# A change to a kernel

A Trainium2 kernel in raw Bass. Each change is traced through the code before it is run; then its result is given, and at the end why.

## The inputs

From the reference program:

~~~python
D_MODEL = 1024
BATCH = 1
SEQ = 2048
DEPTH = 1
DEC_BATCH = 8
DEC_SEQ = 4
PAST_LEN = 8192
PAGE_SIZE = 128
N_MIXERS = 4
D_BRANCH = D_MODEL // N_MIXERS
HEAD_DIM = 64
N_HEADS_A = D_BRANCH // HEAD_DIM
N_HEADS_B = D_BRANCH // HEAD_DIM
LORA_W = 64
LORA_A = 64
B_SHIFT_W = 3 * D_BRANCH + LORA_W + LORA_A
RWKV_SPLITS = (D_BRANCH, 2 * D_BRANCH, 3 * D_BRANCH, 3 * D_BRANCH + LORA_W)
POOL_WINDOWS = (2, 4, 8, 16)
N_POOL_GROUPS = len(POOL_WINDOWS)
POOL_GROUP_DIM = D_BRANCH // N_POOL_GROUPS
POOL_BUF = max(POOL_WINDOWS) - 1
CONV_WIDTH = 31
CONV_BUF = CONV_WIDTH - 1
Q_BLOCK = 128
IN_SIZES = (D_BRANCH, D_BRANCH, D_BRANCH, N_HEADS_A, D_BRANCH,
            B_SHIFT_W, D_BRANCH,
            D_BRANCH, D_BRANCH,
            2 * D_BRANCH, D_BRANCH)
D_IN = sum(IN_SIZES)
D_MIX = N_MIXERS * D_BRANCH
RMS_EPS = 1e-6
LN_EPS = 1e-5
GN_EPS = 64e-5
ATTN_SCALE = HEAD_DIM ** -0.5
kernel_name = 'hymba_fox_rwkv7_pool_conformer_step'
~~~

The reference program's inputs, by name, type and shape:

~~~text
x_prompt: float32 [1, 2048, 1024]
x_sample: float32 [8, 4, 1024]
cache_k: float32 [640, 1, 128, 4, 64]
cache_v: float32 [640, 1, 128, 4, 64]
cache_logf: float32 [640, 1, 128, 4]
state_wkv: float32 [8, 1, 4, 64, 64]
state_shift: float32 [8, 1, 896]
state_pool: float32 [8, 1, 15, 256]
state_conv: float32 [8, 1, 30, 256]
page_table: int32 [8, 64]
norm_g: float32 [1, 1024]
w_in: float32 [1, 1024, 3460]
fox_bf: float32 [1, 4]
rw_mu: float32 [1, 896]
rw_w0: float32 [1, 256]
rw_wup: float32 [1, 64, 256]
rw_a0: float32 [1, 256]
rw_aup: float32 [1, 64, 256]
rw_kk: float32 [1, 256]
rw_ka: float32 [1, 256]
rw_rk: float32 [1, 4, 64]
rw_gn_g: float32 [1, 256]
rw_gn_b: float32 [1, 256]
pool_w: float32 [1, 4, 64, 64]
pool_scale: float32 [1, 256]
conv_w: float32 [1, 31, 256]
conv_b: float32 [1, 256]
ln_g: float32 [1, 256]
ln_b: float32 [1, 256]
pw_out: float32 [1, 256, 256]
w_out: float32 [1, 1024, 1024]
final_norm_g: float32 [1024]
~~~

## The kernel

This version passes the check below. Parts that the changes do not touch are left out, as marked.

~~~python
import concourse.bass as bass
from concourse import mybir
from contextlib import ExitStack, contextmanager
F32 = mybir.dt.float32
BF16 = mybir.dt.bfloat16
I32 = mybir.dt.int32
ALU = mybir.AluOpType
ACT = mybir.ActivationFunctionType
AX = mybir.AxisListType
P = 128
D_MODEL, SEQ, DEC_BATCH, DEC_SEQ = 1024, 2048, 8, 4
SMP = DEC_BATCH * DEC_SEQ
T_ALL = SEQ + SMP
KT = D_MODEL // P
TT = SEQ // P
# ... lines 16 to 20 left out
UC0, U1D, U2D, GC0, R0, K0, V0, WA, GD0, KA, QA, GA, GB0 = 0, 2, 4, 6, 8, 10, 12, 14, 15, 17, 19, 21, 23
N_SLOTS = len(SLOT_COLS)
COL_VF, VF = 512, 260
X_SEEN = (32, 16, 16, 16, 32)
MIX_A, MIX_B, MIX_C, MIX_D = 0, 2, 4, 6
# ... lines 26 to 38 left out
PAGE, N_PAGES = 128, 64
# ... lines 40 to 44 left out
CH = 64
# ... lines 46 to 48 left out
PARS = 2 * NROW + 15 + 240 + 480 + 56
class Chain:
    def __init__(self, eng, sem):
        self.eng, self.sem, self.base, self.n = eng, sem, 0, 0
# ... lines 53 to 69 left out
def build(nc, I, O):
    ctx = ExitStack()
    with ctx:
# ... lines 73 to 75 left out
        def sem(name):
            return ctx.enter_context(nc.semaphore(name))
        zsD = nc.dram_tensor("zsD", [DEC_SEQ, 2, DEC_BATCH * P], F32, kind="Internal").ap()
        ncD = nc.dram_tensor("ncD", [4, SEQ], F32, kind="Internal").ap()
        zT = nc.dram_tensor("zT", [N_SLOTS, P, T_ALL], F32, kind="Internal").ap()
        psum = ctx.enter_context(nc.psum_tensor("psum", [P, 8, 512], F32))
        mixT = nc.dram_tensor("mixT", [8, P, T_ALL], F32, kind="Internal").ap()
# ... lines 83 to 89 left out
        pwo = sb("pwo", [P, 2, 256])
        lora = sb("lora", [P, 2, 256])
# ... lines 92 to 98 left out
        pars = sb("pars", [P, PARS])
# ... lines 100 to 104 left out
        HT = KT * T_ALL
        ARENA = 26200
        big = sb("big", [P, HT + ARENA])
        def area(off, *shape):
            n = 1
            for d in shape:
                n *= d
            a = big[:, off:off + n]
            assert off + n <= HT + ARENA
            if len(shape) == 2:
                a = a.rearrange("p (a b) -> p a b", a=shape[0])
            if len(shape) == 3:
                a = a.rearrange("p (a b c) -> p a b c", a=shape[0], b=shape[1])
            return a
# ... lines 119 to 156 left out
        x_in = [sem(f"x_in{c}") for c in range(CHUNKS)]
# ... lines 158 to 164 left out
        vf_evac = sem("vf_evac")
# ... lines 166 to 172 left out
        z_stored = [sem("z_stored0"), sem("z_stored1")]
        dve_chain = sem("dve_chain")
        consts_in = sem("consts_in")
        c_in = sem("c_in")
        d_in = sem("d_in")
        pooled_ready = sem("pooled_ready")
        gc_in = sem("gc_in")
        gates = sem("gates")
        glu_ready = sem("glu_ready")
        conv_done = sem("conv_done")
        gd_in = sem("gd_in")
        small_mm = sem("small_mm")
        small_read = sem("small_read")
# ... lines 186 to 207 left out
        st_stored = sem("st_stored")
# ... lines 209 to 212 left out
                return 10 + 2 * (g - 9)
            return 20 + g - 19
# ... lines 215 to 221 stand in the diff
        def blocks(j):
            return j // 8 + 1
        def width(j, c):
            return min(512, P * (j // 2 + 1) - 512 * c)
        first_block = [sum(blocks(x) for x in range(j)) for j in range(len(ITEMS) + 1)]
# ... lines 227 to 237 left out
        lo = area(HT + 25306, TT + 1, 4)
# ... lines 239 to 249 left out
        ck_in = [sem("ck_in0"), sem("ck_in1")]
# ... lines 251 to 253 left out
        nl_ready = sem("nl_ready")
# ... lines 255 to 260 left out
        ga_in = sem("ga_in")
        f_pad = sem("f_pad")
        s_mm = sem("s_mm")
        s_max = sem("s_max")
        p_ready = sem("p_ready")
        p_tr = sem("p_tr")
        pT_ready = sem("pT_ready")
        o_mm = sem("o_mm")
        s_read = sem("s_read")
        scaled = sem("scaled")
        o_read = sem("o_read")
        mixa_stored = sem("mixa_stored")
        RHO, ALP, KTI, BTI, VAL = 0, 2, 4, 6, 8
        PW, NPAIR = 2 * P, TT // 2
        rin = area(0, 2, 10, PW)
        def part(base, off, *shape):
            n = 1
# ... lines 278 to 333 left out
        gn_sq_ready = sem("gn_sq_ready")
        gn_pre = sem("gn_pre")
# ... lines 336 to 346 stand in the diff
        sel4 = aux[0:4, 66:98]
        ones_a = area(HT + 25768, P)
        s_new = area(HT + 25896, SMP)
        m33 = area(HT + 25928, KSTEPS + 1)
# ... lines 351 to 365 left out
        gate_s = sb("gate_s", [P, 2, SMP])
        pidx = sb("pidx", [P, DEC_BATCH * DT], I32)
# ... lines 368 to 374 stand in the diff
        v_in = [sem(f"v_in{n}") for n in range(NSLOT)]
        sc_mm = sem("sc_mm")
        sc_read = sem("sc_read")
        qbd_ready = sem("qbd_ready")
        pids_in = sem("pids_in")
# ... lines 380 to 382 left out
        D0 = {n: per_pair[old] * NPAIR for n, old in again.items()}
# ... lines 384 to 398 left out
        def _(sp):
            def x_load(c):
                sp.dma_start(hT[:, :, c * CW:(c + 1) * CW], I['xT'][c]).then_inc(x_in[c], 16)
            def weights(n):
                if n >= 3:
                    sp.wait_ge(z_mm, max(10, 5 * (n - 1)))
                sp.dma_start(wbuf[:, n % 2], I['w_slots'][n]).then_inc(w_in[n % 2], 16)
            xp = I['x_prompt'][0]
            xs = I['x_sample'].rearrange("b t d -> (b t) d")
            sp.dma_start(hT[:, 0:4, 0:CW], I['xT'][0][:, 0:4, :]).then_inc(x_in[0], 16)
# ... lines 409 to 413 left out
            sp.dma_start(w_third, I['w_slots'][2]).then_inc(x_in[CHUNKS - 1], 16)
            for n in range(3, 7):
                weights(n)
            sp.dma_start(pidx[:, :], I['v_index']).then_inc(rows_in, 16)
            sp.dma_start(lidx[:, :], I['logf_index']).then_inc(rows_in, 16)
# ... lines 419 to 423 left out
            sp.dma_start(wvf, I['w_vf']).then_inc(pars_in, 16)
            sp.dma_start(dmask, I['diag_mask']).then_inc(rows_in, 16)
            sp.dma_start(rw_masks, I['rw_masks']).then_inc(rows_in, 16)
            sp.dma_start(bf_b, I['fox_bf'].to_broadcast([P, 4])).then_inc(rows_in, 16)
            sp.dma_start(aux[:, :], I['aux']).then_inc(rows_in, 16)
            sp.wait_ge(v_spread, 16 * DEC_SEQ)
            sp.dma_start(s_wkv[0], I['state_T']).then_inc(s_in, 16)
            for i in range(DEC_SEQ):
                sp.dma_start(v_row[i], zsD[i].unsqueeze(1).to_broadcast([2, 64, 1024])).then_inc(x_in[i], 16)
            for u in range(2):
                sp.wait_ge(z_stored[u], 16 * (11 - u))
            for t in range(2):
                sp.dma_start(qT_s[:, t, :], zT[QA + t][:, SEQ:T_ALL]).then_inc(a_in, 16)
                sp.dma_start(kT_s[:, t, :], zT[KA + t][:, SEQ:T_ALL]).then_inc(a_in, 16)
            sp.wait_ge(s_done, 1)
            sp.dma_start(O['wkvT_sample'], s_wkv[0]).then_inc(wkv_stored, 16)
            sp.wait_ge(wkv_stored, 16)
# ... lines 441 to 497 stand in the diff
            sp.wait_ge(sc_mm, KSTEPS)
            sp.wait_ge(wkv_copied, 1)
            sp.dma_start(O['wkv_prompt'][0, 0].rearrange("h v k -> v h k"), wkv_o[:, :].rearrange("p (h k) -> p h k", h=4)).then_inc(wkv_stored, 16)
            for t in range(2):
                sp.dma_start(g_rkk[:, t, :], rkk[t]).then_inc(gn_in, 16)
                sp.dma_start(g_v[:, t, :], rkv[4 + t]).then_inc(gn_in, 16)
                sp.wait_ge(z_stored[1 - t], 16 * (12 + t))
                sp.dma_start(gate_b[:, t, :], zT[GB0 + t]).then_inc(gn_in, 16)
            def out_weights(e):
                sp.dma_start(wo[e], I['w_out'][0, e * P:(e + 1) * P, :]).then_inc(wo_in, 16)
            for e in range(4):
                out_weights(e)
            def mix_load(T, n=P):
                u, c = T % 2, T * P
                if T < TT:
# ... lines 513 to 518 stand in the diff
                out_weights(e)
            sp.wait_ge(wkv_stored, 32)
# ... lines 521 to 525 left out
            sp.dma_start(gf[:, :], I['final_norm_g'].unsqueeze(0).to_broadcast([P, D_MODEL])).then_inc(pids_in, 16)
            def y_out(rows, u, n=P):
                sp.dma_start(rows, yb[0:n, u, :]).then_inc(kv_stored[u], 16)
            yp = O['y_prompt'][0]
# ... lines 530 to 551 left out
        def _(pool):
# ... lines 553 to 562 left out
            g.memset(lora[:], 0.0).then_inc(made, 1)
# ... lines 564 to 566 left out
            for q in range(4):
                t, h = q // 2, q % 2
                pool.dma_start(pw_diag[h * 64:h * 64 + 64, t, h * 64:h * 64 + 64], I['pool_w'][0, q]).then_inc(consts_in, 16)
            pool.dma_start(pwo[:, :, :], I['pw_out'][0].rearrange("(t p) o -> p t o", p=P)).then_inc(consts_in, 16)
            pool.dma_start(lora[0:64, 0, :], I['rw_wup'][0]).then_inc(consts_in, 16)
            pool.dma_start(lora[64:P, 1, :], I['rw_aup'][0]).then_inc(consts_in, 16)
# ... lines 573 to 579 left out
            def z_ready(slot):
                pool.wait_ge(z_stored[slot % 2], 16 * (slot // 2 + 1))
            def load_ext(dst, slot, buf, width, s):
                z_ready(slot)
                pool.dma_start(dst[:, buf:buf + SEQ], zT[slot][:, 0:SEQ]).then_inc(s, 16)
                pool.dma_start(history(dst, buf + SEQ, width)[:, :, buf:buf + DEC_SEQ], samples(zT[slot])).then_inc(s, 16)
# ... lines 586 to 589 left out
            for t in range(2):
                z_ready(U2D + t)
                pool.dma_start(u2d[:, t, :], zT[U2D + t]).then_inc(d_in, 16)
            pool.wait_ge(glu_ready, 6)
            for t in range(2):
                pool.dma_start(O['poolE'][t], ext_c[:, t, SEQ:POOL_EXT]).then_inc(out_stored, 16)
                pool.dma_start(O['convE'][t], ext_d[:, t, SEQ:CONV_EXT]).then_inc(out_stored, 16)
            pool.wait_ge(pooled_ready, 2)
            for t in range(2):
                z_ready(GC0 + t)
                pool.dma_start(gate_c[:, t, :], zT[GC0 + t]).then_inc(gc_in, 16)
            pool.wait_ge(small_read, reads_through(9))
            for t in range(2):
                pool.dma_start(mixT[MIX_C + t], pooled[:, t, :]).then_inc(mix_stored, 16)
# ... lines 604 to 614 left out
            for t in range(2):
                z_ready(GD0 + t)
                pool.dma_start(gate_d[:, t, :], zT[GD0 + t]).then_inc(gd_in, 16)
            pool.wait_ge(small_read, reads_through(29))
            for t in range(2):
                pool.dma_start(mixT[MIX_D + t], conv[:, t, :]).then_inc(mix_stored, 16)
# ... lines 621 to 651 left out
        def _(pe):
# ... lines 653 to 737 left out
            def value_rows(n):
# ... lines 739 to 743 left out
                else:
                    pe.wait_ge(vf_evac, n - CHUNKS + 1)
# ... lines 746 to 780 left out
            def turn_forget(first):
                if first:
                    pe.wait_ge(made, IDENT)
                    pe.wait_ge(vf_evac, TT + 1)
                    pe.wait_ge(nl_ready, 1)
# ... lines 786 to 826 left out
            def scores(j, c):
                i, pr = ITEMS[j]
# ... lines 829 to 848 left out
            def values(j, c):
                pr = ITEMS[j][1]
# ... lines 851 to 856 stand in the diff
                                                probsT[h][:, k * P:(k + 1) * P], start=(k == 0), stop=(k == j // 2),
# ... lines 858 to 863 stand in the diff
                for c in todo[0:2]:
                    scores(j + 1, c)
                if j > 0:
                    values(j - 1, blocks(j - 1) - 1)
                for c in range(blocks(j)):
                    turn(j, c)
                    if c == 0:
                        for x in todo[2:]:
# ... lines 872 to 877 stand in the diff
            G = ((0, 1), (2, 3))
            XB, SB_, OB = (4, 5), 6, 6
            def mm(out, l, r, start=True, stop=True):
                return nc.tensor.matmul(out, l, r, start=start, stop=stop, skip_group_check=True)
            def rwkv_pair(i, u, first):
# ... lines 883 to 979 left out
                def local(s):
                    at('tr', s + 1)
                    at('q', s + 1)
                    for t in range(2):
                        for n in range(2):
                            for hh in range(2):
                                for c in range(2):
                                    h = 2 * t + hh
                                    last = mm(psum[halves[hh], G[s][c], t * CH:(t + 1) * CH], tok[s][halves[c], 1, hc[h]] if n == 0 else sol[s][halves[c], h, CH:P],
# ... lines 989 to 995 stand in the diff
                tail(0)
                grams(1)
                tail(1)
                keys(0)
# ... lines 1000 to 1004 left out
                square(1, 0)
# ... lines 1006 to 1017 stand in the diff
                queries(1)
# ... lines 1019 to 1021 left out
            def carry(i, before, j):
# ... lines 1023 to 1026 left out
                if j < 4:
# ... lines 1028 to 1037 left out
                    for t in range(2):
                        for hh in range(2):
                            last = mm(psum[halves[hh], SB_, t * CH:(t + 1) * CH], trans[s][halves[hh], 2 * t + c, :], state[halves[hh], u * 4 + j, t * CH:(t + 1) * CH])
# ... lines 1041 to 1044 left out
                for s in range(2):
                    for t in range(2):
                        for c in range(2):
                            for hh in range(2):
# ... lines 1049 to 1068 stand in the diff
                rwkv_pair(i, 0, False)
                rwkv_pair(i, 1, False)
            for j in range(5):
                carry(NPAIR // 2, -1, j)
            pe.wait_ge(sc_read, KSTEPS)
            for ct in range(4):
                mm(psum[32 * ct:32 * ct + 32, 7, 0:SMP], sel4, nc_s[:, :], True, False)
            for n in range(4):
                e, pr = n // 2, n % 2
                for ct in range(4):
                    b = 2 * ct + e
                    last = mm(psum[32 * ct:32 * ct + 32, 7, 0:SMP], qbd[:, pr, b * 32:(b + 1) * 32], kT_s[:, pr, :], False, n == 3)
            last.then_inc(D['new_mm'], 1)
            pe.wait_ge(R['st'], 8 * NPAIR)
# ... lines 1083 to 1179 left out
        def _(act):
            act.dma_start(hT[:, 4:8, 0:CW], I['xT'][0][:, 4:8, :]).then_inc(x_in[0], 16)
# ... lines 1182 to 1215 left out
            def a_(out, in_, f, s, **kw):
                nc.scalar.activation(out, in_, f, **kw).then_inc(s, 1)
# ... lines 1218 to 1287 left out
            for n in range(19, 24):
                for c in range(CHUNKS):
# ... lines 1290 to 1294 left out
                    if n == 22 and c == 1:
# ... lines 1296 to 1299 left out
                        for i in range(DEC_SEQ):
                            act.dma_start(zsD[i].rearrange("h (b x) -> b h x", x=P), pars[i:SMP:DEC_SEQ, 339:595].rearrange("b (h x) -> b h x", h=2)).then_inc(v_spread, 16)
# ... lines 1302 to 1317 left out
            def soft(j, h):
                n = P * (j // 2 + 1)
                if h == 0:
                    act.wait_ge(s_max, j + 1)
                a_(rows_[j % 2][h][:, 0:n], rows_[j % 2][h][:, 0:n], ACT.Exp, p_ready, bias=nb[:, j % 2, h:h + 1], accum_out=lsum[:, j % 2, h:h + 1])
# ... lines 1323 to 1327 left out
                    act.wait_ge(p_tr, 2 * b + h + 1)
                    nc.scalar.copy(probsT[h][:, c * 512:c * 512 + width(j, c)], psum[:, 4 + h, 0:width(j, c)]).then_inc(pT_ready, 1)
# ... lines 1330 to 1338 stand in the diff
                    if more and c == min(1, blocks(j) - 1):
                        soft(j + 1, 0)
# ... lines 1341 to 1400 left out
            def probs_turned(blk):
                act.wait_ge(D['pT_tr'], D0['pT_tr'] + blk + 1)
                for hf in range(2):
                    x = blk * 1024 + hf * 512
                    nc.scalar.copy(scores_[:, x:x + 512], psum[:, 6 + hf, :]).then_inc(D['pT'], 1)
# ... lines 1406 to 1436 left out
        def _(dve):
            ch = Chain(dve, dve_chain)
            v = nc.vector
            dve.wait_ge(x_in[0], 32)
# ... lines 1441 to 1527 left out
            for n in range(7):
# ... lines 1529 to 1536 left out
                v.scalar_tensor_tensor(o[:, 0:SHIFT_EXT - 1], o[:, 0:SHIFT_EXT - 1], par7[:, 8 + n:9 + n],
                                       e[:, 1:SHIFT_EXT], ALU.mult, ALU.add).then_inc(sh_done, 1)
# ... lines 1539 to 1604 left out
            v.memset(vtok[:, TT, 256:VF], 0.0).then_inc(f_pad, 1)
# ... lines 1606 to 1609 left out
            for i in range(DEC_SEQ):
                dve.wait_ge(x_in[i], X_SEEN[i] + 16)
# ... lines 1612 to 1626 left out
            dve.wait_ge(vf_evac, TT + 1)
            v.tensor_tensor(lx, vtok[:, :, 256:VF], bf_b.unsqueeze(1).to_broadcast([P, TT + 1, 4]), ALU.add).then_inc(f_pre, 1)
# ... lines 1629 to 1631 left out
            v.tensor_tensor(lx, la, lx, ALU.subtract).then_inc(nl_ready, 1)
            dve.wait_ge(nl_ready, 1)
            v.tensor_scalar(lo, lx, -1.0, None, ALU.mult).then_inc(nl_ready, 1)
            dve.wait_ge(made, ONES_A)
            for n in range(4):
                if n in (0, 3):
                    dve.wait_ge(f_tr, n // 3 + 1)
                ch.link(v.tensor_tensor_scan(nc_[:, n * 512:(n + 1) * 512], ones_a[0:4, 0:1].to_broadcast([4, 512]), psum[0:4, 5 + n % 3, :],
                                             0.0 if n == 0 else nc_[:, n * 512 - 1:n * 512], ALU.mult, ALU.add))
# ... lines 1641 to 1644 left out
            for i in range(1, DEC_SEQ):
                ch.link(v.tensor_tensor(samples(nc_)[:, :, i], samples(nc_)[:, :, i - 1], fs[:, :, i], ALU.add))
            v.tensor_copy(nc_s[:, :], nc_[:, SEQ:T_ALL]).then_inc(f_copied, 1)
            dve.wait_ge(f_copied, 2)
            dve.sem_inc(nc_ready, 1)
            def diagonal(j):
# ... lines 1651 to 1657 stand in the diff
                b, w, last = first_block[j] + c, width(j, c), c == blocks(j) - 1
                if c == 0 and j == 1:
                    for u in range(2):
                        dve.wait_ge(z_stored[u], 16 * (13 - u))
# ... lines 1662 to 1664 left out
                for h in range(2):
                    row, bank = rows_[j % 2][h][:, c * 512:c * 512 + w], psum[:, 2 * (b % 2) + h, 0:w]
# ... lines 1667 to 1679 left out
            def negate(j):
# ... lines 1681 to 1687 left out
                v.tensor_scalar(nb[:, j % 2, :], mxd[:, j % 2, :], -1.0, None, ALU.mult).then_inc(s_max, 1)
            def scale_rows(j):
                dve.wait_ge(p_ready, 2 * j + 2)
                ch.link(v.reciprocal(linv[:, j % 2, :], lsum[:, j % 2, :]))
                for h in range(2):
# ... lines 1693 to 1703 stand in the diff
                    ch.link(v.memset(scores_[:, 0:1], 0.0))
                x = 1 + n * 1024
                ch.link(v.tensor_tensor_scan(scores_[:, x:x + 1024], ones_a[:, 0:1].to_broadcast([P, 1024]), scores_[:, x:x + 1024],
                                             0.0 if n == 0 else scores_[:, x - 1:x], ALU.mult, ALU.add))
            def decode_queries():
                ch.link(v.memset(qbd[:, :, :], 0.0))
                for h in range(4):
                    pr, hs = h // 2, slice((h % 2) * CH, (h % 2) * CH + CH)
                    to = qbd[hs, pr, :].rearrange("p (c e x) -> p c e x", c=4, e=2)
                    of = qT_s[hs, pr, :].rearrange("p (c e q) -> p c e q", c=4, e=2)
                    for e in range(2):
                        x = e * 16 + h * 4
                        ch.mark(v.tensor_copy(to[:, :, e, x:x + 4], of[:, :, e, :]))
                ch.join()
                dve.sem_inc(qbd_ready, 1)
            dve.wait_ge(ck_in[0], 16)
            for j in range(-1, len(ITEMS)):
                if j + 1 < len(ITEMS):
                    diagonal(j + 1)
                    for c in range(blocks(j + 1)):
# ... lines 1724 to 1742 stand in the diff
                def at(n, k, back=False):
                    if back and first:
# ... lines 1745 to 1747 left out
                def heads4(bank):
                    return psum[:, bank, 0:256].rearrange("p (h c) -> p h c", h=4)
                def masked_m():
                    at('gm_mm', 1)
                    at('sq_mm', 10, back=True)
                    for s in range(2):
                        v.tensor_tensor(mpow[s][:, 0].rearrange("p (t b) c -> p b t c", b=2), psum[:, XB[0]:XB[1] + 1, s * P:(s + 1) * P].rearrange("p b (t c) -> p b t c", t=2),
                                        mask_m[:, :].unsqueeze(1).unsqueeze(1).to_broadcast([P, 2, 2, CH]), ALU.mult).then_inc(R['gm'], 1)
                def masked(s):
                    at('gram', s + 1)
                    at('o1_mm', s + 1, back=True)
                    for b in range(2):
                        v.tensor_tensor(gmx[s][:, b::2, 0:4, :].rearrange("p t (n a) c -> p t n (a c)", n=2), psum[:, G[s][b], :].rearrange("p (t n c) -> p t n c", t=2, n=2),
                                        mask[:, :, :].rearrange("p a c -> p (a c)").unsqueeze(1).unsqueeze(1).to_broadcast([P, 2, 2, P]), ALU.mult).then_inc(R['gb'], 1)
                def first_inverse(s):
                    at('gb', 2 * s + 2)
                    at('x_mm', s + 1, back=True)
                    v.tensor_tensor(tinv[s][:, 0], gmx[s][:, :, 1, :], id64[:, :].unsqueeze(1).to_broadcast([P, 4, CH]), ALU.add).then_inc(R['tt0'], 1)
# ... lines 1766 to 1768 left out
                def inverse(s, l):
# ... lines 1770 to 1774 left out
                    v.tensor_tensor(tinv[s][:, l % 2], tinv[s][:, (l - 1) % 2], heads4(XB[s]), ALU.add).then_inc(R['tt'], 1)
# ... lines 1776 to 1784 left out
                def increments():
                    at('d_mm', 1)
                    at('pcur', 1)
                    v.tensor_tensor(d_st[:, :, :].rearrange("p c (n k) -> p c n k", n=4), psum[:, XB[0]:XB[1] + 1, 0:256].rearrange("p c (n k) -> p c n k", n=4),
                                    pcur[:, :, :].unsqueeze(3).to_broadcast([P, 2, 4, CH]), ALU.mult).then_inc(R['d'], 1)
                tail = (lambda j: None) if first else (lambda j: carry(i, u - 1, j))
                masked_m()
                tail(0)
                masked(0)
# ... lines 1794 to 1814 stand in the diff
                    queries(s)
                increments()
            def carry(i, before, j):
# ... lines 1818 to 1821 left out
                if j < 4:
# ... lines 1823 to 1825 left out
                    to = u * 4 + j + 1 if j < 3 else (1 - u) * 4
                    for t in range(2):
                        ts, c, n = slice(t * CH, (t + 1) * CH), j % 2, j // 2 * 2 + t
                        v.scalar_tensor_tensor(state[:, to, ts], psum[:, SB_, ts], pcur[:, c, n:n + 1], d_st[:, c, n * CH:(n + 1) * CH], ALU.mult, ALU.add).then_inc(R['st'], 1)
                    return
# ... lines 1831 to 1837 stand in the diff
                                    o_loc[s][:, :, :], ALU.add).then_inc(R['o'], 1)
            rwkv_pair(0, 0, True)
            rwkv_pair(0, 1, False)
            for i in range(1, NPAIR // 2):
                rwkv_pair(i, 0, False)
                rwkv_pair(i, 1, False)
            for j in range(5):
                carry(NPAIR // 2, -1, j)
# ... lines 1846 to 1850 left out
            dve.wait_ge(sc_read, KSTEPS)
# ... lines 1852 to 1854 left out
            for g, (t, cs) in enumerate(pieces):
                dve.wait_ge(gn_mm, g + 1)
                v.scalar_tensor_tensor(o_rw[:, t, cs], psum[:, g % 4, 0:CW], -1.0 / 64, o_rw[:, t, cs], ALU.mult, ALU.add).then_inc(gn_read, 1)
# ... lines 1858 to 1865 left out
            for c in range(CHUNKS):
# ... lines 1867 to 1874 left out
                for t in range(2):
                    v.scalar_tensor_tensor(o_rw[:, t, cs], o_rw[:, t, cs], par[:, t, PGB:PGB + 1], gate_b[:, t, cs], ALU.add, ALU.mult).then_inc(mixb_ready, 1)
# ... lines 1877 to 1892 left out
            dve.wait_ge(pids_in, 32)
            def residual(T, n=P):
# ... lines 1895 to 1898 left out
                v.tensor_tensor(row, row, psum[0:n, 2 * u:2 * u + 2, :].rearrange("p a b -> p (a b)"), ALU.add).then_inc(D['y_sum'], 1)
# ... lines 1900 to 1914 left out
            for T in range(TT):
                residual(T)
                if T == TT - 1:
                    final(T)
                    keep_values(DEC_BATCH - 1)
                    outputs_of(DEC_BATCH - 1)
                else:
# ... lines 1922 to 1928 stand in the diff
            final(TT, SMP)
OUTS = [('y_prompt', (1, 2048, 1024)), ('y_sample', (8, 4, 1024)),
        ('kT', (2, 128, 2080)), ('v_prompt', (1, 1, 2048, 4, 64)), ('logf_prompt', (1, 1, 2048, 4)),
        ('wkv_prompt', (1, 1, 4, 64, 64)), ('v_sample', (8, 1, 4, 4, 64)), ('logf_sample', (8, 1, 4, 4)),
        ('wkvT_sample', (128, 1024)), ('shiftE', (7, 128, 1 + SMP)), ('poolE', (2, 128, POOL_BUF + DEC_BATCH * POOL_S)),
        ('convE', (2, 128, CONV_BUF + DEC_BATCH * CONV_S))]
RESULTS = ('y_prompt', 'y_sample', 'k_prompt', 'v_prompt', 'logf_prompt', 'wkv_prompt', 'shift_prompt', 'pool_prompt', 'conv_prompt',
           'k_sample', 'v_sample', 'logf_sample', 'wkv_sample', 'shift_sample', 'pool_sample', 'conv_sample')
def kernel(**inputs):
# ... lines 1938 to 1941 left out
    arrays, I = {}, {}
    given = dict(inputs)
    keys = np.asarray(given.pop('cache_k'))[:, 0, ::-1].reshape(-1, PAGE, 2, 2, 64)
# ... lines 1945 to 1971 left out
    pages = np.asarray(given.pop('page_table')).astype(np.int32)
# ... lines 1973 to 1976 left out
    for name, a in given.items():
        a = np.ascontiguousarray(a)
        arrays["in_" + name] = a
        I[name] = nc.dram_tensor("in_" + name, a.shape, mybir.dt.from_np(a.dtype), kind="ExternalInput").ap()
    O = {n: nc.dram_tensor("out_" + n, s, F32, kind="ExternalOutput").ap() for n, s in OUTS}
# ... lines 1982 to 1986 left out
    keys = np.ascontiguousarray(out['kT'].reshape(256, T_ALL).T)
# ... lines 1988 to 1996 left out
~~~

## The check

Each version is built for the chip and then run in the instruction-level simulator with its race detector on. The run must end, and the outputs must be finite and agree with the reference within bounds. A version can fail by a data race, a semaphore race, a deadlock, NaN or inf, wrong values, a read of memory that it has not written, or a refusal by the build. The simulator fills memory that was never written with NaN and refuses most reads of bytes that still belong to an earlier tile.

## Change 1, to the kernel above

~~~diff
--- before.py
+++ after.py
@@ -215,7 +215,7 @@
         kq = area(HT + 13010, 2, 2, T_ALL)
         wvf = area(HT + 21330, KT, VF)
         vtok = area(HT + 8590, TT + 1, VF)
-        gate_a = area(12480, 2, T_ALL)
+        gate_a = [pars[:, 99 + n * P:99 + (n + 1) * P] for n in range(4)]
         rows_ = [[area(h * SEQ, SEQ) for h in range(2)], [zst[:, h, 0:SEQ] for h in range(2)]]
         probsT = (wbuf[:, :, :, :].rearrange("p a b c -> p (a b c)"), area(10240, SEQ))
         ITEMS = [(i, pr) for i in range(TT) for pr in range(2)]
@@ -336,11 +336,16 @@
         gn_root = sem("gn_root")
         mixb_ready = sem("mixb_ready")
         NSLOT, NRING, KSTEPS = 4, 3, 32
+        KEYS_AT = (6, 8, 10, 12, 14, 16, 18, 20, 22, 24, 25, 26, 27, 28, 29, 30)
+        SUMS_AT = (3, 11, 17, 19, 21, 23, 25, 27)
+        KEARLY = len(KEYS_AT)
+        KPAIR = (KSTEPS - KEARLY) // NPAIR
         scores_ = area(HT, 8193)
         k_ring = [x.rearrange("p (b i r c) -> p b i r c", b=DEC_BATCH, i=2, r=2)
                   for x in (area(HT + 17448, 4096), area(HT + 21544, 4096), zst[:, :, :].rearrange("p a b -> p (a b)")[:, 0:4096])]
         v_slot = area(HT + 17448, NSLOT, KV_ROW)
-        qbd = area(HT + 13010, 2, DEC_BATCH * 32)
+        qbd = lora
+        k_early = area(12480, 4096).rearrange("p (b i r c) -> p b i r c", b=DEC_BATCH, i=2, r=2)
         aux = area(HT + 25640, P)
         head_of, flip_of = aux[:, 0:1], aux[:, 1:2]
         nmask, sel = aux[:, 2:34], aux[:, 34:66].rearrange("p (e x) -> p e x", e=2)
@@ -368,7 +373,9 @@
         lidx = sb("lidx", [P, N_PAGES], I32)
         pidf = sb("pidf", [P, DEC_BATCH * DT])
         lidf = sb("lidf", [P, N_PAGES])
-        pids = area(HT + 14216, DEC_BATCH * N_PAGES)[0:1].bitcast(I32)
+        pids = pwo[0:1, :, :].rearrange("p t o -> p (t o)").bitcast(I32)
+        gate_in = [(x_in[n], X_SEEN[n] + 16) for n in range(4)]
+        k_early_in, K_EARLY0 = x_in[4], X_SEEN[4]
         idx_ready = sem("idx_ready")
         lf_in = sem("lf_in")
         k_in = [sem(f"k_in{n}") for n in range(NRING)]
@@ -441,57 +448,78 @@
             for t in range(2):
                 for m, first in ((0, KA), (1, QA)):
                     sp.dma_start(kq[:, m, t, :], zT[first + t]).then_inc(kq_in, 16)
+            sp.dma_start(pids[:, :], I['page_order'].rearrange("t b -> (t b)").unsqueeze(0)).then_inc(pids_in, 16)
+            def gate_load(j):
+                i, pr = ITEMS[j]
+                sp.dma_start(gate_a[j % 4], zT[GA + pr][:, i * P:(i + 1) * P]).then_inc(gate_in[j % 4][0], 16)
+            def gate_store(j):
+                i, pr = ITEMS[j]
+                sp.wait_ge(o_read, j + 1)
+                sp.dma_start(mixT[MIX_A + pr][:, i * P:(i + 1) * P], gate_a[j % 4]).then_inc(mixa_stored, 16)
+                if j + 3 < len(ITEMS):
+                    if j > 0:
+                        sp.wait_ge(mixa_stored, 16 * j)
+                    gate_load(j + 3)
+            for t in range(2):
+                sp.wait_ge(z_stored[1 - t], 16 * (11 + t))
+            for t in range(2):
+                sp.dma_start(gate_s[:, t, :], zT[GA + t][:, SEQ:T_ALL]).then_inc(ga_in, 16)
+            for j in range(3):
+                gate_load(j)
             sp.wait_ge(nc_ready, 1)
             sp.dma_start(ncD, nc_[:, 0:SEQ]).then_inc(nc_kept, 16)
             sp.wait_ge(nc_kept, 16)
             sp.dma_start(ck_first, ncD[:, 0:512].unsqueeze(0).to_broadcast([P, 4, 512])).then_inc(ck_in[0], 16)
             sp.wait_ge(z_mm, 5 * N_SLOTS)
-            for t in range(2):
-                sp.wait_ge(z_stored[1 - t], 16 * (11 + t))
-                sp.dma_start(gate_a[:, t, 0:512], zT[GA + t][:, 0:512]).then_inc(ga_in, 16)
             sp.dma_start(ck_rest, ncD[:, 512:SEQ].unsqueeze(0).to_broadcast([P, 4, SEQ - 512])).then_inc(ck_in[1], 16)
-            for t in range(2):
-                sp.dma_start(gate_a[:, t, 512:], zT[GA + t][:, 512:]).then_inc(ck_in[1], 16)
-            sp.wait_ge(o_read, 12)
-            for t in range(2):
-                sp.dma_start(O['kT'][t], zT[KA + t]).then_inc(st_stored, 16)
-            sp.wait_ge(vf_evac, TT + 1)
-            sp.dma_start(O['v_prompt'][0, 0].rearrange("(n p) h d -> p n (h d)", p=P), vtok[:, 0:TT, 0:256]).then_inc(st_stored, 16)
-            sp.dma_start(O['v_sample'].rearrange("b l t h d -> (b l t) (h d)"), vtok[0:SMP, TT, 0:256]).then_inc(st_stored, 16)
-            sp.wait_ge(nl_ready, 2)
-            sp.dma_start(O['logf_prompt'][0, 0].rearrange("(n p) h -> p n h", p=P), lo[:, 0:TT, :]).then_inc(st_stored, 16)
-            sp.dma_start(O['logf_sample'].rearrange("b l t h -> (b l t) h"), lo[0:SMP, TT, :]).then_inc(st_stored, 16)
-            sp.dma_start(O['shiftE'], zT[R0:R0 + 7, :, SEQ - 1:T_ALL]).then_inc(st_stored, 16)
-            sp.wait_ge(st_stored, 16 * 7)
-            sp.wait_ge(s_max, len(ITEMS))
-            sp.dma_start(pids[:, :], I['page_order'].rearrange("t b -> (t b)").unsqueeze(0)).then_inc(pids_in, 16)
             sp.wait_ge(pids_in, 16)
             def key_pages(k):
-                if k >= NRING:
+                if k < KEARLY:
+                    if k > 0:
+                        sp.wait_ge(sc_mm, k)
+                elif k - KEARLY >= NRING:
                     sp.wait_ge(sc_mm, k - NRING + 1)
                 _, pages = nc.values_load_multi_w_load_instructions(
                     pids[0:1, k * 16:(k + 1) * 16], engines=[mybir.EngineType.SP],
                     skip_runtime_bounds_check_because="page_table holds page numbers of the cache by its definition")
+                to, s = (k_early, k_early_in) if k < KEARLY else (k_ring[(k - KEARLY) % NRING], k_in[(k - KEARLY) % NRING])
                 for n, page in enumerate(pages):
-                    sp.dma_start(k_ring[k % NRING][:, n % DEC_BATCH, n // DEC_BATCH, :, :], I['k_pages'][bass.ds(page, 1)].rearrange("o p r c -> (o p) r c")).then_inc(k_in[k % NRING], 16)
+                    sp.dma_start(to[:, n % DEC_BATCH, n // DEC_BATCH, :, :], I['k_pages'][bass.ds(page, 1)].rearrange("o p r c -> (o p) r c")).then_inc(s, 16)
+            for j in range(len(ITEMS) - 2):
+                if j == 2:
+                    key_pages(0)
+                if j in KEYS_AT and KEYS_AT.index(j) + 1 < KEARLY:
+                    key_pages(KEYS_AT.index(j) + 1)
+                gate_store(j)
+                if j == 11:
+                    for t in range(2):
+                        sp.dma_start(O['kT'][t], zT[KA + t]).then_inc(st_stored, 16)
+                    sp.wait_ge(vf_evac, TT + 1)
+                    sp.dma_start(O['v_prompt'][0, 0].rearrange("(n p) h d -> p n (h d)", p=P), vtok[:, 0:TT, 0:256]).then_inc(st_stored, 16)
+                    sp.dma_start(O['v_sample'].rearrange("b l t h d -> (b l t) (h d)"), vtok[0:SMP, TT, 0:256]).then_inc(st_stored, 16)
+                    sp.wait_ge(nl_ready, 2)
+                    sp.dma_start(O['logf_prompt'][0, 0].rearrange("(n p) h -> p n h", p=P), lo[:, 0:TT, :]).then_inc(st_stored, 16)
+                    sp.dma_start(O['logf_sample'].rearrange("b l t h -> (b l t) h"), lo[0:SMP, TT, :]).then_inc(st_stored, 16)
+                    sp.dma_start(O['shiftE'], zT[R0:R0 + 7, :, SEQ - 1:T_ALL]).then_inc(st_stored, 16)
+            sp.wait_ge(st_stored, 16 * 7)
+            sp.wait_ge(s_max, len(ITEMS))
             def pair_load(n):
                 u = n % 2
                 sp.dma_start(rin[:, u, 0:8, :], rwS.rearrange("m t p c -> p (m t) c")[:, :, n * PW:(n + 1) * PW]).then_inc(r_in[u], 16)
                 sp.dma_start(rin[:, u, 8:10, :], rkv[4:6].rearrange("t p c -> p t c")[:, :, n * PW:(n + 1) * PW]).then_inc(r_in[u], 16)
-            key_pages(0)
+            key_pages(KEARLY)
             sp.wait_ge(p_tr, 2 * first_block[len(ITEMS) - 1])
             pair_load(0)
             sp.wait_ge(p_tr, 2 * first_block[len(ITEMS)])
-            key_pages(1)
-            sp.wait_ge(o_read, len(ITEMS))
+            key_pages(KEARLY + 1)
+            gate_store(len(ITEMS) - 2)
+            gate_store(len(ITEMS) - 1)
             pair_load(1)
-            for t in range(2):
-                sp.dma_start(mixT[MIX_A + t][:, 0:SEQ], gate_a[:, t, 0:SEQ]).then_inc(mixa_stored, 16)
-            key_pages(2)
+            key_pages(KEARLY + 2)
             for n in range(NPAIR):
-                for j in range(4):
-                    if n * 4 + j + NRING < KSTEPS:
-                        key_pages(n * 4 + j + NRING)
+                for j in range(KPAIR):
+                    if KEARLY + n * KPAIR + j + NRING < KSTEPS:
+                        key_pages(KEARLY + n * KPAIR + j + NRING)
                 if n + 2 < NPAIR:
                     sp.wait_ge(R['q'], 2 * n + 2)
                     pair_load(n + 2)
@@ -513,6 +541,7 @@
                     sp.dma_start(mt[u][:, 0:2, 0:n], mixT[MIX_A:MIX_A + 2].rearrange("e p t -> p e t")[:, :, c:c + n]).then_inc(q_in[u], 16)
                 sp.dma_start(mt[u][:, 2:6, 0:n], mixT[MIX_C:MIX_D + 2].rearrange("e p t -> p e t")[:, :, c:c + n]).then_inc(q_in[u], 16)
             sp.wait_ge(D['new_mm'], D0['new_mm'] + 1)
+            sp.wait_ge(mixa_stored, 16 * len(ITEMS))
             mix_load(0)
             sp.wait_ge(gn_mm, 4 * CHUNKS)
             for e in range(4, 8):
@@ -851,6 +880,8 @@
                 pe.wait_ge(pT_ready, 2 * (first_block[j] + c) + 2)
                 if c == 0 and j >= 2:
                     pe.wait_ge(o_read, j - 1)
+                if c == 0 and j - 1 in KEYS_AT:
+                    pe.wait_ge(sc_read, KEYS_AT.index(j - 1) + 1)
                 for k in range(4 * c, 4 * c + width(j, c) // P):
                     for h in range(2):
                         last = nc.tensor.matmul(psum[h * 64:h * 64 + 64, 6 + j % 2, 0:P], vtok[:, k, (2 * pr + h) * 64:(2 * pr + h + 1) * 64],
@@ -858,6 +889,23 @@
                                                 tile_position=(0, h * 64), skip_group_check=True)
                 if c == blocks(j) - 1:
                     last.then_inc(o_mm, 1)
+            def key_step(k, bank, pages):
+                if k > 0:
+                    pe.wait_ge(sc_read, k)
+                for n in range(4):
+                    e, pr = n // 2, n % 2
+                    for ct in range(4):
+                        b = 2 * ct + e
+                        last = nc.tensor.matmul(psum[32 * ct:32 * ct + 32, bank, 0:256].rearrange("p (i c) -> p i c", i=2), qbd[:, pr, b * 32:(b + 1) * 32],
+                                                pages[:, b, :, pr, :], start=(n == 0), stop=(n == 3), skip_group_check=True)
+                last.then_inc(sc_mm, 1)
+            def early_keys(j):
+                k = KEYS_AT.index(j)
+                if k == 0:
+                    pe.wait_ge(qbd_ready, 1)
+                pe.wait_ge(k_early_in, K_EARLY0 + 256 * (k + 1))
+                pe.wait_ge(o_read, j)
+                key_step(k, 6 + (j + 1) % 2, k_early)
             scores(0, 0)
             for j in range(len(ITEMS)):
                 todo = list(range(blocks(j + 1))) if j + 1 < len(ITEMS) else []
@@ -872,6 +920,8 @@
                             scores(j + 1, x)
                     else:
                         values(j, c - 1)
+                if j in KEYS_AT:
+                    early_keys(j)
             values(len(ITEMS) - 1, blocks(len(ITEMS) - 1) - 1)
             halves = [slice(0, CH), slice(CH, P)]
             hc = [slice(h * CH, (h + 1) * CH) for h in range(4)]
@@ -989,7 +1039,11 @@
                                               gmx[s][halves[c], h, 2 if n == 0 else 0, :], n == 0, n == 1)
                     last.then_inc(R['o1_mm'], 1)
                 def keys(j):
-                    key_step((2 * i + u) * 4 + j)
+                    n = (2 * i + u) * KPAIR + j
+                    if n == 0:
+                        pe.wait_ge(o_read, len(ITEMS))
+                    pe.wait_ge(k_in[n % NRING], 256 * (n // NRING + 1))
+                    key_step(KEARLY + n, 7, k_ring[n % NRING])
                 tail = (lambda j: None) if first else (lambda j: carry(i, u - 1, j))
                 grams_m()
                 grams(0)
@@ -1006,12 +1060,11 @@
                 tail(4)
                 keys_values(0)
                 keys_values(1)
-                keys(1)
                 for l in range(1, 6):
                     square(0, l)
                     square(1, l)
-                    if l in (2, 4):
-                        keys(1 + l // 2)
+                    if l == 2:
+                        keys(1)
                 solve(0)
                 solve(1)
                 queries(0)
@@ -1049,20 +1102,6 @@
                                 x = s * 256 + t * P + c * CH
                                 last = mm(psum[halves[hh], OB, x:x + CH], state[halves[hh], u * 4 + 2 * s + c, t * CH:(t + 1) * CH], qT_r[s][halves[hh], t, c * CH:(c + 1) * CH])
                 last.then_inc(R['o2_mm'], 1)
-            def key_step(k):
-                if k == 0:
-                    pe.wait_ge(qbd_ready, 1)
-                    pe.wait_ge(o_read, len(ITEMS))
-                pe.wait_ge(k_in[k % NRING], 256 * (k // NRING + 1))
-                if k > 0:
-                    pe.wait_ge(sc_read, k)
-                for n in range(4):
-                    e, pr = n // 2, n % 2
-                    for ct in range(4):
-                        b = 2 * ct + e
-                        last = mm(psum[32 * ct:32 * ct + 32, 7, 0:256].rearrange("p (i c) -> p i c", i=2), qbd[:, pr, b * 32:(b + 1) * 32],
-                                  k_ring[k % NRING][:, b, :, pr, :], n == 0, n == 3)
-                last.then_inc(sc_mm, 1)
             rwkv_pair(0, 0, True)
             rwkv_pair(0, 1, False)
             for i in range(1, NPAIR // 2):
@@ -1330,9 +1369,6 @@
             for h in range(2):
                 soft(0, h)
             for j in range(len(ITEMS)):
-                if j == 8:
-                    act.wait_ge(ck_in[1], 48)
-                    a_(gate_s[:, :, :], gate_a[:, :, SEQ:T_ALL], ACT.Copy, gates)
                 more = j + 1 < len(ITEMS)
                 for c in range(blocks(j)):
                     turned(j, c)
@@ -1651,7 +1687,7 @@
                 i, pr = ITEMS[j]
                 c, x = i // 4, i % 4 * P
                 if j == 8:
-                    dve.wait_ge(ck_in[1], 48)
+                    dve.wait_ge(ck_in[1], 16)
                 ch.link(v.tensor_tensor(ck_diag[:, j % 2], decays(c)[:, 2 * pr:2 * pr + 2, x:x + P], dmask.unsqueeze(1).to_broadcast([P, 2, P]), ALU.add))
             def row_max(j, c):
                 i, pr = ITEMS[j]
@@ -1693,11 +1729,16 @@
                     v.tensor_scalar(diag[:, j % 2, h, :], ident[:, :], linv[:, j % 2, h:h + 1], None, ALU.mult).then_inc(scaled, 1)
             def finish(j):
                 i, pr = ITEMS[j]
-                gate = gate_a[:, pr, i * P:(i + 1) * P]
                 dve.wait_ge(o_mm, j + 1)
-                if j == 0:
-                    dve.wait_ge(ga_in, 32)
-                v.tensor_tensor(gate, psum[:, 6 + j % 2, 0:P], gate, ALU.mult).then_inc(o_read, 1)
+                dve.wait_ge(gate_in[j % 4][0], gate_in[j % 4][1] + 16 * (j // 4 + 1))
+                v.tensor_tensor(gate_a[j % 4], psum[:, 6 + j % 2, 0:P], gate_a[j % 4], ALU.mult).then_inc(o_read, 1)
+            def key_scores(k, bank):
+                dve.wait_ge(sc_mm, k + 1)
+                x = scores_[:, k * 256:(k + 1) * 256]
+                v.tensor_tensor_reduce(x, psum[:, bank, 0:256], x, 1.0, 0.0, ALU.add, ALU.max, m33[:, k:k + 1]).then_inc(sc_read, 1)
+            def early_scores(j):
+                if j in KEYS_AT:
+                    key_scores(KEYS_AT.index(j), 6 + (j + 1) % 2)
             def forget_sums(n):
                 if n == 0:
                     dve.wait_ge(lf_in, 16 * N_PAGES)
@@ -1724,19 +1765,18 @@
                         row_max(j + 1, c)
                         if j >= 1 and c == min(1, blocks(j + 1) - 1):
                             finish(j - 1)
+                            early_scores(j - 1)
                     negate(j + 1)
                     scale_rows(j + 1)
-                    if 20 <= j < 28:
-                        forget_sums(j - 20)
+                    if j == 1:
+                        decode_queries()
+                    if j in SUMS_AT:
+                        forget_sums(SUMS_AT.index(j))
                 else:
                     v.memset(state[:, 0, :], 0.0).then_inc(state_zero, 1)
-                    decode_queries()
                     finish(j - 1)
+                    early_scores(j - 1)
             finish(len(ITEMS) - 1)
-            def key_scores(k):
-                dve.wait_ge(sc_mm, k + 1)
-                x = scores_[:, k * 256:(k + 1) * 256]
-                v.tensor_tensor_reduce(x, psum[:, 7, 0:256], x, 1.0, 0.0, ALU.add, ALU.max, m33[:, k:k + 1]).then_inc(sc_read, 1)
             XB, SB_, OB = (4, 5), 6, 6
             G = ((0, 1), (2, 3))
             def rwkv_pair(i, u, first):
@@ -1794,21 +1834,20 @@
                 tail(1)
                 masked(1)
                 first_inverse(0)
-                key_scores((2 * i + u) * 4)
+                key_scores(KEARLY + (2 * i + u) * KPAIR, 7)
                 tail(2)
                 power(0, 0)
                 first_inverse(1)
                 tail(3)
                 power(1, 0)
                 tail(4)
-                key_scores((2 * i + u) * 4 + 1)
                 for l in range(1, 6):
                     for s in range(2):
                         if l < 5:
                             power(s, l)
                         inverse(s, l)
-                    if l in (2, 4):
-                        key_scores((2 * i + u) * 4 + 1 + l // 2)
+                    if l == 2:
+                        key_scores(KEARLY + (2 * i + u) * KPAIR + 1, 7)
                 at('st', 8, back=True)
                 v.tensor_copy(pcur[:, :, :].rearrange("p c (s t) -> p c s t", s=2), pend[:, :, bass.ds(i * 8 + 4 * u, 4)].rearrange("p t (s c) -> p c s t", s=2)).then_inc(R['pcur'], 1)
                 for s in range(2):
@@ -1831,7 +1870,6 @@
                 at('o2_mm', 1)
                 at('o1', 2)
                 if isinstance(i, int) and i == 0 and before == 0:
-                    dve.wait_ge(mixa_stored, 32)
                     ch.mark(v.tensor_copy(o_rw[:, :, SEQ:T_ALL], o_smp[:, :, :]))
                 for s in range(2):
                     v.tensor_tensor(o_rw[:, :, bass.ds(i * (4 * P) + (2 * before + s) * P, P)], psum[:, OB, s * 256:(s + 1) * 256].rearrange("p (t c) -> p t c", t=2),
@@ -1922,7 +1960,7 @@
                     final(T)
                     finished(T)
             dve.wait_ge(D['o'], D0['o'] + 4 * DEC_BATCH)
-            dve.wait_ge(gates, 1)
+            dve.wait_ge(ga_in, 32)
             dve.wait_ge(D['y_mm'], D0['y_mm'] + TT - 1)
             v.tensor_tensor(mt[0][:, 0:2, 0:SMP], o_s[:, :, :], gate_s[:, :, :], ALU.mult).then_inc(mixas_ready, 1)
             residual(TT, SMP)
~~~

### Trace

1. The hunks in order.
 - `gate_a`: four 128-column slots in `pars[:, 99:611]`.
 - Constants `KEYS_AT` (16 entries), `SUMS_AT` (8), KEARLY=16, KPAIR=2. `qbd` moves onto `lora`, and `k_early` is new at 12480..16576.
 - `pids` moves onto `pwo`. `gate_in` reuses `x_in[0..3]`, and `k_early_in` reuses `x_in[4]`.
 - SP: early `pids` load, `gate_s` by DMA on `ga_in`, `gate_load`/`gate_store`, early key pages, ring loop for steps 16 to 31, and a `mixa_stored` wait of 512.
 - PE: `early_keys` in banks 6/7, a new wait in `values`, two key steps per pair.
 - ACT: copy to `gate_s` removed.
 - DVE: `ck_in[1]` wait 48 becomes 16, `finish` uses slots, `early_scores`, sums and `decode_queries` earlier, `mixa_stored` wait removed, `gates` becomes `ga_in`.

2. `gate_a` bytes. 4*128=512 columns, 99..611. The `zsD` copy reads `pars[...,339:595]`; SP passes `v_spread >= 64` before the gate loads, so that copy has landed. Who last reads columns 99..339 stands in left-out lines; nothing printed reads them later.

3. `x_in` reuse. Do `v_row` and gate increments mix on `x_in[0..3]`? DVE waits `X_SEEN[i] + 16` for `v_row`, and SP waits `s_done` before any gate load. `s_done` ends the sample work, so the earlier increments are consumed. `finish(j)` waits base + 16*(j//4+1): j=0 gives +16, j=17 gives +80, j=31 gives +128, and each slot gets 8 loads. For `x_in[4]`, the base is 32 and each key step adds 16*16=256, matching `K_EARLY0 + 256 * (k + 1)`. Since `key_pages(k)` first waits `sc_mm >= k`, no two steps are in flight. Counts close.

4. `pids` on `pwo[0:1]`: 512 I32 words fit 2*256. `pids_in` is 16, awaited by SP, and `gf` later makes 32. The load needs PE's `pwo` reads finished; the small matmul schedule is left out, so this stays unproved either way. `qbd` on `lora`: 2*8*32=512 columns fit. DVE writes it at j=1, after attention has begun on PE. `decode_queries` reads `qT_s`; its `a_in` wait is in left-out lines.

5. `k_early` overlays the end of hT. SP has waited `z_mm` at 5*N_SLOTS, and `nc_ready` follows `vf_evac` TT+1 on DVE, so hT readers are done. The later `o_rw` copy and writes come after `key_scores(15)` on DVE, which waits `sc_mm >= 16`; that increment sits on PE's last early matmul. The removed `mixa_stored` wait is therefore not needed there.

6. Key timing, first trip. PE ends j=6 with `early_keys(6)`, k=0, bank 7, after `o_read >= 6`, so `finish(5)` has read bank 7. DVE's `early_scores(6)` follows `finish(6)` in its iteration 7. `values(7,0)` writes bank 7 and waits `sc_read >= 1`. Is that a cycle? `finish(6)` needs only `values(6, last)`, which PE issues before `values(7,0)`. No cycle.
 Middle, j=24: k=9, and SP's `key_pages(10)` waits `sc_mm >= 10`; gates through 26 were already loaded at `gate_store(23)`. DVE and PE can reach that step.
 Last, j=30: k=15 in bank 7; DVE's else branch runs `finish(30)` then `early_scores(30)`, and `values(31,0)` waits `sc_read >= 16`. SP's j=29 issued `key_pages(15)`. No deadlock.

7. Sums before scores. `key_scores(k)` needs `forget_sums(k//4)`: k=4 runs in iteration 15, sum 1 at 11; k=8 in 23, sum 2 at 17; k=12 in 28, sum 3 at 19. The scan seed for n is element 1024n, first altered by k=4n, after sum n. Closed, provided the log-forget gather (left-out lines) does not depend on a later item.

8. Ring steps. `n = (2*i+u)*2+j` covers 0..15; PE waits `256*(n//3+1)`. `key_pages(19)` waits `sc_mm >= 17`, so step 16 has left slot 0. `key_pages(18)` into `zst` follows `gate_store(31)`, so `o_read` is 32. Closed.

9. Gate slot reuse on SP. `gate_store(j)` issues the store of slot j%4 on `mixa_stored`, then
 `sp.wait_ge(mixa_stored, 16 * j)`
 `gate_load(j + 3)`.
 Load j+3 writes slot (j+3)%4=(j-1)%4, so store j-1 must have read it. Which stores may be in flight at that wait? At j=1, stores 0 and 1 have both been issued and none awaited; the wait is 16, while both together give 32. At j=2 the previous wait was 16, and stores 1 and 2 may both be running against a wait of 32. At j=28, stores 27 and 28 against 448.

10. Can anything order store j-1 before store j completes? Store j's issue waits `o_read >= j + 1`, a DVE count that says nothing of the earlier store. The key-page waits concern `sc_mm`. Both stores go out from SP. The Trainium skill, in DMA: Bandwidth & Descriptors, says completion is not FIFO per issuing engine, and warns that two in-flight DMAs sharing a semaphore let the later one's early engine completions fill the count for the earlier. Here each 128-partition store spreads over 16 engines, each posting +1. So 16 at j=1 can be a mix of increments from stores 0 and 1, and `gate_load(4)` can overwrite slot 0 while store 0 still reads part of it. The suspicion stands.

11. Do neighbouring semaphores share the fault? The gate loads use four semaphores, one load in flight on each: the next load of a slot follows `o_read` of its previous use. `k_in` and `ga_in` waits ask for all issued increments. The final `mixa_stored` wait of 512 asks for all 32 stores, so it is sound.

12. Remaining counts. `ck_in[1]` now gets only `ck_rest`, 16, matching the DVE wait. `ga_in` gets two DMAs, 32, matching the last DVE wait, and `gate_s` is its own buffer. The removed ACT copy fed only `gates`, whose printed wait also goes.

13. Ranking. The one fault shown by printed lines is the partial wait on `mixa_stored` with two stores in flight, met first at j=1, on every schedule in which the detector treats completions as unordered. The wait itself is met by different increments. The unproved places (`pwo` readers, `a_in`, gather start) rank lower. If same-queue stores are held to be ordered, the rest closes. The forecast is a semaphore race.

Verdict before the run: it fails with a semaphore race (chance of passing: 35 in 100).

### Result

The version failed with a semaphore race.

~~~text
SemaphoreRace: SP (I-152) waits for semaphore $191 mixa_stored >= 16, which can be met by SP (I-147) (incremented it to 16) and also by SP (I-150) (incremented it to 32): on hardware the wait may pass after either.
~~~

## Trying a fix

Steps 9 and 10 found this fault: SP's first wait for `mixa_stored >= 16` is at j = 1, where stores 0 and 1 are both in flight and reach 16 and 32 together. This repair has store j - 1 complete before store j is issued, so the wait moves above the store.

~~~diff
--- before.py
+++ after.py
@@ -456,8 +456,8 @@
                 i, pr = ITEMS[j]
                 sp.wait_ge(o_read, j + 1)
+                if j > 0:
+                    sp.wait_ge(mixa_stored, 16 * j)
                 sp.dma_start(mixT[MIX_A + pr][:, i * P:(i + 1) * P], gate_a[j % 4]).then_inc(mixa_stored, 16)
                 if j + 3 < len(ITEMS):
-                    if j > 0:
-                        sp.wait_ge(mixa_stored, 16 * j)
                     gate_load(j + 3)
             for t in range(2):
~~~

At the moved wait exactly j stores have been issued, worth 16 * j, so only their full completion meets it; store j is ordered after the wait. Load j + 3 still follows store j - 1, which read the same slot. The final count stays 512, and no cycle arises, since a store waits on nothing after its issue. The remaining risk is a fault that the first message hid, likely in the reuse of `pwo`, `lora` or `pars`, whose earlier readers stand in left-out lines. Chance of passing: 72 in 100.

The patched version passed the check.

The pass confirms that waiting before the store removes the reported race; the patched version was not run on a chip. The count now identifies completed stores, so the fault is gone, but with more order than needed: two gate stores can no longer overlap, and stores 29 to 31 wait although no gate load follows them. The mention of `pwo`, `lora` and `pars` rests on left-out lines.

## Why change 1 failed

The deciding rule comes from the message and from the Trainium skill (DMA: Bandwidth & Descriptors): two DMAs in flight on one semaphore can fill each other's count.

Before the change the gate columns were loaded once and never refilled by later gate loads. The wait `dve.wait_ge(mixa_stored, 32)` asked for all that the two stores of `gate_a` could add.

On a chip, `gate_load(4)` could overwrite part of slot 0 while store 0 still reads it, as step 10 has it, only where the two move the same bytes through different rings: within one ring a later packet's write comes after an earlier packet's read. This was not run.

The trace in hindsight. Steps 9 and 10 decided it.

Step 12 is false in "The removed ACT copy fed only `gates`": `a_(gate_s[:, :, :], gate_a[:, :, SEQ:T_ALL], ACT.Copy, gates)` also wrote `gate_s`, which the last multiply reads; the new DMA on `ga_in` now fills it.

Step 6 is false in "`finish(6)` needs only `values(6, last)`": it also waits for gate load 6, which SP issues in `gate_store(3)`, so there is still no cycle.

Steps 2, 4, 5 and 7 leaned on left-out lines: the early readers of `pars`, the last reads of `pwo`, the `a_in` wait, hT's readers and the place of `o_rw`, and the forget gather. The patched version leaves the printed code for these unchanged, so the check finds no fault there; that settles nothing about a chip.

To carry over. When a change refills buffers after a partial count, list the DMAs in flight on that semaphore at each wait: a wait for less than everything issued identifies the finished stores only if each increment it does not count is ordered after those it counts.
